# A change to a kernel

A Trainium2 kernel in raw Bass. Each change is traced through the code before it is run; then its result is given, and at the end why.

## The inputs

From the reference program:

~~~python
D_MODEL = 1024
BATCH = 1
SEQ = 1024
DEPTH = 1
DEC_BATCH = 8
DEC_SEQ = 1
PAST_LEN = 8192
PAGE_SIZE = 128
MIX_W = D_MODEL // 2
CHUNK = 128
A_GROUPS = 4
CONV_B = 3
POOL_WINDOWS = (2, 4, 8, 16)
POOL_CTX = 15
CONV_D = 31
N_BRANCH = 4
N_GROUPS_MOE = 4
EXPERTS_PER_GROUP = 8
N_EXPERTS = N_GROUPS_MOE * EXPERTS_PER_GROUP
TOP_K = 2
D_EXPERT = D_MODEL // 4
MOE_BLOCK = 128
EPS = 1e-6
D_IN = 2 * MIX_W + 3 * MIX_W + MIX_W + 2 * MIX_W + N_BRANCH * D_MODEL
SPLITS = (MIX_W, 2 * MIX_W, 3 * MIX_W, 4 * MIX_W, 5 * MIX_W, 6 * MIX_W, 7 * MIX_W, 8 * MIX_W)
kernel_name = 'hybrid_gmlp_conv_pool_conformer_hmoe_step'
~~~

The reference program's inputs, by name, type and shape:

~~~text
x_prompt: float32 [1, 1024, 1024]
x_sample: float32 [8, 1, 1024]
state_conv_b: float32 [1, 8, 2, 512]
state_pool: float32 [1, 8, 15, 512]
state_conv_d: float32 [1, 8, 30, 512]
c_prompt: float32 [1, 1024]
c_sample: float32 [8, 1024]
w_mod: float32 [1, 1024, 6144]
b_mod: float32 [1, 6144]
norm1_g: float32 [1, 1024]
norm2_g: float32 [1, 1024]
w_in: float32 [1, 1024, 8192]
a_ln_g: float32 [1, 512]
a_ln_b: float32 [1, 512]
a_ws: float32 [1, 4, 128, 128]
a_bs: float32 [1, 4, 128]
conv_b_w: float32 [1, 3, 512]
pool_w: float32 [1, 4, 128, 128]
pool_scale: float32 [1, 512]
conv_d_w: float32 [1, 31, 512]
conv_d_b: float32 [1, 512]
d_ln_g: float32 [1, 512]
d_ln_b: float32 [1, 512]
w_branch: float32 [1, 4, 512, 1024]
w_out: float32 [1, 1024, 1024]
w_rg: float32 [1, 1024, 4]
b_rg: float32 [1, 4]
w_re: float32 [1, 1024, 32]
b_re: float32 [1, 32]
w_eg: float32 [1, 32, 1024, 256]
w_eu: float32 [1, 32, 1024, 256]
w_ed: float32 [1, 32, 256, 1024]
final_g: float32 [1024]
~~~

## The kernel

This version passes the check below. Parts that the changes do not touch are left out, as marked.

~~~python
from contextlib import ExitStack
import numpy as np
import concourse.bass as bass
from concourse import mybir
F32 = mybir.dt.float32
F32R = mybir.dt.float32r
I32 = mybir.dt.int32
U32 = mybir.dt.uint32
ALU = mybir.AluOpType
ACT = mybir.ActivationFunctionType
AXX = mybir.AxisListType.X
P = 128
D = 1024
KD = D // P
LP = 1024
NS = 8
T = LP + NS
NT = 3
TT = T // NT
W = 512
KW = W // P
NV = 1 + NS
CD = 31
PC = 15
EPS = 1e-6
SLAB = 2 * D
TILES = LP // P + 1
NE = 32
NG = 4
FE = 256
BLOCKS = 50
MIN_BLOCKS = 18
NPAIR = 24
GUW = KD * 2 * FE
WB = 4
YB = 6
EW = GUW + 2 * D
GLW = CD - 1 + T
SW = T + 32
MIX_PAIRS = {"D": 4, "A": 2, "B": 6, "C": 2}
N_GROUPS = 2 * (sum(MIX_PAIRS.values()) + 4 * KD)
# ... lines 42 to 45 left out
def columns():
    at, where = 0, {}
    for name, n in (("ident", P), ("ones", P), ("cT", KD * 32),
                    ("cbw", 3 * KW), ("cdw", KW * CD), ("cdb", KW), ("dlg", KW), ("dlb", KW), ("pscale", KW),
                    ("ws00", KW), ("bs00", KW), ("st_b", KW * NS * 2), ("poolw", KW * P), ("inv", KW * PC),
                    ("modT", 16 * NV), ("psums", KW * NS), ("dsums", KW * NS), ("stats", 16),
                    ("tail_b", KW * 10), ("tail_p", KW * 23), ("smp", 2 * NS)):
        where[name] = (at, at + n)
        at += n
    return where, at
COLS, SMALL = columns()
LOADED = COLS["modT"][0]
def early_columns():
    at, where = 0, {}
    for name, n in (("wv", KD * W), ("st_d", KW * NS * (CD - 1)), ("st_p", KW * NS * PC), ("alg", W),
                    ("alb", W), ("aws", KW * P), ("abs", KW * P), ("vs", W)):
        where[name] = (at, at + n)
        at += n
    return where, at
ECOLS, _ = early_columns()
EARLY_LOADED = ECOLS["vs"][0]
def routing_columns():
    at, where = 0, {}
    for name, n in (("tri", P), ("iota", NE), ("thr", TILES), ("blocks", BLOCKS), ("after", BLOCKS), ("places", P),
                    ("pair", NPAIR), ("sign", NPAIR),
                    ("tokens", TILES), ("br", NG + NE), ("wr", KD * (NG + NE))):
        where[name] = (at, at + n)
        at += n
    return where, at
R3, R3W = routing_columns()
BE = 150
class Steps:
    def __init__(self, eng, sem):
        self.eng, self.sem, self.n = eng, sem, 0
    def link(self, ins):
        ins.then_inc(self.sem, 1)
        self.n = self.n + 1
        self.eng.wait_ge(self.sem, self.n)
    def loop(self, i, first, per):
        self.base, self.first, self.per = self.n, first, per
        self.n = (i - first) * per + self.base
    def done(self, turns):
        self.n = self.base + turns * self.per
def evacuated(q):
    n = (6 if q % 2 == 0 else 4) + q // 2
    if q >= Q0["C"]:
        n += min(2, (q - Q0["C"]) // 2)
        if q % 2:
            n += min(2, (q - Q0["C"] + 1) // 2)
    return n
def build(nc, A, O):
    ctx = ExitStack()
    with ctx:
        def sem(name):
            return ctx.enter_context(nc.semaphore(name))
        def tensor(name, shape, dtype=F32, where=ctx):
            return where.enter_context(nc.sbuf_tensor(name, shape, dtype))
        sm = tensor("sm", [P, SMALL])
        wts = tensor("wts", [P, 2, TILES])
# ... lines 105 to 108 left out
            we = tensor("we", [P, WB, EW], F32, c3)
            xg = tensor("xg", [P, 2, D], F32, c3)
            xgT = tensor("xgT", [P, 2, KD, P], F32, c3)
# ... lines 112 to 114 left out
            hmT = tensor("hmT", [P, 2, P], F32, c3)
            yb = tensor("yb", [P, 2, D], F32, c3)
            g2r = tensor("g2r", [P, 2, D], F32, c3)
            fg = tensor("fg", [P, D], F32, c3)
            x1 = tensor("x1", [P, YB, D], F32, c3)
            cs = tensor("cs", [P, 8], F32, c3)
        def area(name, width, *holders):
            out = []
            for tensors in holders:
                with ExitStack() as held:
                    out += [tensor(*t, held) for t in tensors]
            tensor(name, [P, width])
            return out
# ... lines 128 to 142 left out
        S = tensor("S", [P, 3 * SW])
        zeros = tensor("zeros", [P, 512])
        m, m_lo = area("area_m", KD * T, [("m", [P, KD * T], F32)], [("m_lo", [P, KD, T], F32R)])
        ps = ctx.enter_context(nc.psum_tensor("ps", [P, 8, 512], F32))
        def c(name):
            a, b = COLS[name]
            return sm[:, a:b]
        def e(name):
            a, b = ECOLS[name]
            return m[:, a:b]
# ... lines 153 to 158 left out
        ident, ones = c("ident"), c("ones")
# ... lines 160 to 192 left out
        def sbf(n, off=0, width=T):
            return S[:, n * SW + off:n * SW + off + width]
        def ln_row(n):
            return G[:, (n % KW) * T:(n % KW + 1) * T]
        def three(ap):
            return ap.rearrange("p (a t) -> p a t", a=NT)
        def pset(s):
            return ps[:, 3 * s:3 * s + 3, 0:TT]
# ... lines 201 to 281 left out
        xg_in = [sem("xg_in0"), sem("xg_in1")]
        we_in = [sem("we_in%d" % j) for j in range(WB)]
        wd_in = [sem("wd_in%d" % j) for j in range(WB)]
        turned = sem("turned")
        xgT_done = sem("xgT_done")
        gu_prod = sem("gu_prod")
        silu_done = sem("silu_done")
        hm_done = sem("hm_done")
        hm_turned = sem("hm_turned")
        hmT_done = sem("hmT_done")
        y_prod = sem("y_prod")
        y_copied = sem("y_copied")
        y_out = [sem("y_out0"), sem("y_out1")]
        gathers = sem("gathers")
        fg_in, g2_in = sem("fg_in"), sem("g2_in")
        y12_in = [sem("y12_in%d" % j) for j in range(TILES)]
        x1_in = [sem("x1_in%d" % j) for j in range(YB)]
        y1_scaled = sem("y1_scaled")
        c_sq_in, c_sq = sem("c_sq_in"), sem("c_sq")
        c_var, c_rstd = sem("c_var"), sem("c_rstd")
        c_normed, c_done = sem("c_normed"), sem("c_done")
        out_st = [sem("out_st%d" % j) for j in range(YB)]
        y12 = we[:, :, :].rearrange("p a n -> p (a n)").rearrange("p (t c n) -> p t c n", c=2, n=D)
        modd = nc.dram_tensor("mod_scratch", (2, P, 512), F32).ap()
        x1d = nc.dram_tensor("x1_scratch", (T, D), F32).ap()
        h2d = nc.dram_tensor("h2_scratch", (T, D), F32).ap()
        yd = nc.dram_tensor("y_scratch", (BLOCKS * P, D), F32).ap()
        def tile_rows(t):
            return (t * P, P) if t < TILES - 1 else (LP, NS)
        def r(name):
            a, b = R3[name]
            return r3[:, a:b]
        def send(sp, t):
            at, n = tile_rows(t)
            sp.wait_ge(c_done, t + 1)
            sp.dma_start(O["y"][at:at + n, :], x1[0:n, t % YB, :]).then_inc(out_st[t % YB], 16)
        def load_x1(sp, t):
            at, n = tile_rows(t)
            sp.dma_start(x1[0:n, t % YB, :], x1d[at:at + n, :]).then_inc(x1_in[t % YB], 16)
        def load_rows(sp, dst, dst_s, vec, done):
            by_vector = modd.rearrange("s (j v) n -> s v j n", v=32)
            halves = slice(2 * (vec % 2), 2 * (vec % 2) + 2)
            two_ = lambda ap: ap.rearrange("p (a n) -> p a n", a=2)
            if dst is not None:
                sp.dma_start(two_(dst), by_vector[vec // 2, 0, halves, :].partition_broadcast(P)).then_inc(done, 16)
            if dst_s is not None:
                sp.dma_start(two_(dst_s), by_vector[vec // 2, 1:NV, halves, :]).then_inc(done, 16)
        def pooled_in(ch):
            return 2 if ch % 2 == 0 else 1
        block = ctx.enter_context(nc.Block())
        @block.sync
        def _(sp):
            sp.dma_start(sm[:, 0:LOADED], A["small"]).then_inc(small_in, 16)
            def load_slab(j):
                sp.dma_start(slab[j], A["w_mod"][j]).then_inc(slab_in[j if j < 8 else j % 4], 16)
# ... lines 337 to 391 left out
            def load_wo(k):
                if k >= 3:
                    for a in range(2):
                        sp.wait_ge(wo_lo_done[a], (k - 1 - a) // 2)
                sp.dma_start(wo_raw[k % 3], A["w_out"][:, k, :]).then_inc(wo_in[k % 3], 16)
            def load_x(t):
                at, n = tile_rows(t)
                sp.dma_start(xt[0:n, t % 2, :], A["x_tok"][at:at + n, :]).then_inc(xt_in[t % 2], 16)
# ... lines 400 to 418 left out
            for t in range(TILES):
                at, n = tile_rows(t)
                sp.wait_ge(x1_done, t + 1)
                sp.dma_start(x1d[at:at + n, :], xt[0:n, t % 2, :]).then_inc(x1_out[t % 2], 16)
                sp.wait_ge(h2_done, t + 1)
                sp.dma_start(h2d[at:at + n, :], h2[0:n, t % 2, :]).then_inc(h2_out[t % 2], 16)
# ... lines 425 to 435 left out
            def load_experts(b, place, wait):
                ex = sp.value_load(block_e[0:1, bass.ds(b, 1)], min_val=0, max_val=NE - 1)
                if wait:
                    sp.wait_ge(gu_prod, b - 3)
                sp.dma_start(we[:, place, 0:GUW], A["w_exp"][bass.ds(ex, 1), :, 0:GUW].rearrange("o p n -> (o p) n")
                             ).then_inc(we_in[place], 16)
                if wait:
                    sp.wait_ge(y_prod, b - 3)
                sp.dma_start(we[:, place, GUW:], A["w_exp"][bass.ds(ex, 1), :, GUW:].rearrange("o p n -> (o p) n")
                             ).then_inc(wd_in[place], 16)
            for b in range(WB):
                if b == 2:
                    sp.wait_ge(gathers, 2)
                    sp.wait_ge(blocks_done, 2)
                load_experts(b, b, False)
            rest = sp.value_load(block_e[0:1, BLOCKS:BLOCKS + 1], min_val=0, max_val=NPAIR - 1)
            with sp.Fori(0, NPAIR // 2 - 1) as j:
                for pair in range(2):
                    with sp.If(2 * j + pair + 2 < rest + 1):
                        for s in range(2):
                            load_experts(4 * j + 4 + 2 * pair + s, 2 * pair + s, True)
            sp.wait_ge(y_zero, 16 * 2 * (BLOCKS - MIN_BLOCKS))
            load_rows(sp, g2r[:, 0, :], g2r[0:NS, 1, :], 3, g2_in)
            sp.dma_start(fg[:, :], A["final_g"]).then_inc(fg_in, 16)
            for t in range(YB):
                load_x1(sp, t)
            for t in range(TILES):
                send(sp, t)
                if t >= 1 and t + YB - 1 < TILES:
                    sp.wait_ge(out_st[t - 1], 16)
                    load_x1(sp, t + YB - 1)
            for j in range(YB):
                sp.wait_ge(out_st[j], 16 * (2 if j + YB < TILES else 1))
            sp.wait_ge(stored, 16 * 7)
        @block.tensor
        def _(pe):
            pe.wait_ge(small_in, 16)
            def mod_slab(j):
                pe.wait_ge(slab_in[j if j < 8 else j % 4], 16 if j < 8 else 16 * (j // 4))
                k = j % KD
                for q in range(4):
                    mmi = pe.matmul(ps[32 * q:32 * q + 32, 7 if j // KD == 2 else 6, :], cT[:, k, :],
                                    slab[j][:, q * 512:(q + 1) * 512], start=(k == 0), stop=(k == KD - 1))
                mmi.then_inc(slab_used, 1)
            for j in range(8):
                mod_slab(j)
                if j == 2:
                    pe.wait_ge(sq_added, KD - 1)
                    for t in range(TILES):
                        at, n = tile_rows(t)
                        mmi = pe.matmul(ps[0:n, 0, t:t + 1], sbf(2, at, n), ones[:, 0:1], start=True, stop=True)
                    mmi.then_inc(sq_prod, 1)
# ... lines 488 to 515 left out
            def group(q, s, before, rh, rl, nk):
                pe.wait_ge(hi_done, q + 1)
                pe.wait_ge(lo_done, q + 1)
                pe.wait_ge(evac[s], before)
                for k in range(nk):
                    for x, (w, rr) in enumerate(((w_hi, rh), (w_hi, rl), (w_lo, rh))):
                        for a in range(NT):
                            mmi = pe.matmul(ps[:, 3 * s + a, 0:TT], w[:, s, k, :], rr[:, k, a, :],
                                            start=(k == 0 and x == 0), stop=(k == nk - 1 and x == 2))
                mmi.then_inc(grp, 1)
            def pairs_of(name, first=0):
                q0 = Q0[name]
                gates = name[0] == "g"
                with pe.Fori(first, MIX_PAIRS.get(name, KD)) as i:
                    group(q0 + 2 * i, 0, evacuated(q0) + i, h3h, h3l, KD)
                    if gates:
                        pe.wait_ge(y_done, KW * (1 + "ABCD".index(name[1])))
                        group(q0 + 2 * i + 1, 1, evacuated(q0 + 1) + i, yh3, yl3, KW)
                    else:
                        group(q0 + 2 * i + 1, 1, evacuated(q0 + 1) + i, h3h, h3l, KD)
# ... lines 536 to 553 left out
            def pool_mix(ch):
                s = ch % 2
                pe.wait_ge(pooled, ch + 1)
                for a in range(NT):
                    mmi = pe.matmul(ps[:, 3 * s + a, 0:TT], poolw[:, ch, :],
                                    sbf(pooled_in(ch), PC + a * TT, TT), start=True, stop=True)
                mmi.then_inc(pool_prod, 1)
            def ln_sums(which):
                pe.wait_ge(evac[1], evacuated(Q0["C"] + 1 + 2 * which) - 1)
                for ch in range(KW):
                    if which == 1:
                        pe.wait_ge(ln_sq, ch + 1)
                    elif ch == 0:
                        pe.wait_ge(ln_in, 1)
                    for a in range(NT):
                        rhs = dc[:, ch, a * TT:(a + 1) * TT] if which == 0 else ln_row(ch + 1)[:, a * TT:(a + 1) * TT]
                        mmi = pe.matmul(ps[:, 3 + a, 0:TT], ones, rhs, start=(ch == 0), stop=(ch == KW - 1))
                    mmi.then_inc(ln_prod, 1)
# ... lines 572 to 604 left out
            def turn_h2(t):
                at, n = tile_rows(t)
                pe.wait_ge(h2_done, t + 1)
                if t:
                    pe.wait_ge(h2T_done, t)
                for k in range(KD):
                    mmi = pe.transpose(ps[:, 4 + k // 4, (k % 4) * P:(k % 4) * P + n],
                                       h2[0:n, t % 2, k * P:(k + 1) * P], ident[0:n, 0:n])
                mmi.then_inc(h2_turned, 1)
            def logits(t):
                at, n = tile_rows(t)
                pe.wait_ge(h2T_done, t + 1)
                if t:
                    pe.wait_ge(logit_read, t)
                else:
                    pe.wait_ge(r3_in, 16)
                for k in range(KD):
                    mmi = pe.matmul(ps[0:n, 6, 0:36], h2T[:, k, 0:n], r("wr").rearrange("p (k n) -> p k n", k=KD)[:, k, :],
                                    start=(k == 0), stop=(k == KD - 1))
                mmi.then_inc(logit_prod, 1)
            MS = MK[:, 2, :].rearrange("p (t e) -> p t e", t=TILES)
            def ranks(t):
                pe.wait_ge(mask_done, min(t + 1, TILES))
                for u in range(min(t + 1, TILES)):
                    mmi = pe.matmul(ps[:, 7, t * NE:(t + 1) * NE], r("tri") if u == t else ones, MS[:, u, :],
                                    start=(u == 0), stop=(u == min(t, TILES - 1)))
                return mmi
# ... lines 632 to 654 left out
            def turn(i, s, first=False):
                b = 2 * i + s
                pe.wait_ge(xg_in[s], 16 * (i + 1))
                if not first:
                    pe.wait_ge(xgT_done, b)
                for k in range(KD):
                    mmi = pe.transpose(ps[:, k // 4, (k % 4) * P:(k % 4 + 1) * P], xg[:, s, k * P:(k + 1) * P], ident)
                mmi.then_inc(turned, 1)
            def turn_hidden(b):
                pe.wait_ge(hm_done, b + 1)
                for f in range(2):
                    mmi = pe.transpose(ps[:, 4, f * P:(f + 1) * P], hm[:, f * P:(f + 1) * P], ident)
                mmi.then_inc(hm_turned, 1)
            def gate_up(b, s, place, loads):
                pe.wait_ge(we_in[place], 16 * loads)
                pe.wait_ge(xgT_done, b + 1)
                wv = we[:, place, 0:KD * 2 * FE].rearrange("p (k n) -> p k n", k=KD)
                for k in range(KD):
                    mmi = pe.matmul(ps[:, 2 + s, :], xgT[:, s, k, :], wv[:, k, :], start=(k == 0), stop=(k == KD - 1))
                mmi.then_inc(gu_prod, 1)
            def down(b, place, loaded, first=False):
                pe.wait_ge(wd_in[place], loaded)
                pe.wait_ge(hmT_done, b + 1)
                if not first:
                    pe.wait_ge(y_copied, b)
                wv = we[:, place, KD * 2 * FE:].rearrange("p (f n) -> p f n", f=2)
                for a in range(2):
                    for f in range(2):
                        mmi = pe.matmul(ps[:, 5 + a, :], hmT[:, f, :], wv[:, f, a * 512:(a + 1) * 512],
                                        start=(f == 0), stop=(f == 1))
                mmi.then_inc(y_prod, 1)
# ... lines 686 to 692 left out
            with pe.Fori(0, NPAIR // 2) as j:
                for p in range(2):
                    i = 2 * j + 1 + p
                    with pe.If(i < rest + 1):
                        for s in range(2):
                            b, place = 4 * j + 2 + 2 * p + s, (2 + 2 * p + s) % WB
                            turn(i + s, 1 - s)
                            turn_hidden(b - 1)
                            gate_up(b, s, place, j + 1 + p)
                            down(b - 1, (place - 1) % WB, 16 * j + 16 + 16 * (p if s else 0))
            turn_hidden(2 * rest + 1)
            with pe.If(odd > 0):
                down(2 * rest + 1, 1, 8 * rest + 16)
            with pe.If(odd < 1):
                down(2 * rest + 1, 3, 8 * rest + 8)
        @block.scalar
        def _(act):
            act.wait_ge(x_in, 16)
            act.wait_ge(small_in, 16)
            for k in range(KD):
                if k >= 2:
                    act.wait_ge(sq_added, max(1, k - 2))
                act.activation(sbf(k % 2), xT[:, k, :], ACT.Square).then_inc(sq_ready, 1)
            act.wait_ge(rstd_in, 1)
            act.activation(st[:, 0:TILES], st[:, 0:TILES], ACT.Sqrt).then_inc(rstd_ready, 1)
            act.wait_ge(wv_in, 16)
            for a in range(2):
                half = slice(a * KD * W // 2, (a + 1) * KD * W // 2)
                act.activation(y_hi[:, half], e("wv")[:, half], ACT.Copy).then_inc(wv_hi, 1)
            act.wait_ge(h_f32, 1)
            act.activation(h_hi[:, :, LP:T], h_f[:, :, LP:T], ACT.Copy).then_inc(h_hi_done, 1)
            for k in range(KD):
                act.activation(h_hi[:, k, 0:LP], xT[:, k, 0:LP], ACT.Identity, bias=modT[:, k, 0:1],
                               scale=modT[:, 8 + k, 0:1]).then_inc(h_hi_done, 1)
            def split_hi(pr, s, wait=True):
                act.wait_ge(raw_in, 16 * (pr + 1))
                if wait:
                    act.wait_ge(grp, 2 * pr + s - 1)
                act.activation(w_hi[:, s, :, :].rearrange("p k n -> p (k n)"), raw[:, s, :], ACT.Copy
                               ).then_inc(hi_done, 1)
            for t in range(TILES):
# ... lines 734 to 740 left out
                act.activation(sbf(s, 0, W)[0:n], ps[0:n, 3 * s, :], ACT.Gelu_apprx_tanh,
                               accum_out=st[0:n, 4 * s:4 * s + 1]).then_inc(evac[s], 1)
                act.wait_ge(v_dve, 2 * t + 1)
                act.activation(sbf(2, 0, W)[0:n], sbf(s, 0, W)[0:n], ACT.Square,
                               accum_out=st[0:n, 4 * s + 1:4 * s + 2]).then_inc(v_act, 1)
                act.wait_ge(v_dve, 2 * t + 2)
                act.activation(st[0:n, 4 * s + 2:4 * s + 3], st[0:n, 4 * s + 2:4 * s + 3], ACT.Sqrt).then_inc(v_act, 1)
# ... lines 748 to 766 left out
            def merged_hi(j):
                act.wait_ge(m_ready, j + 1)
                act.activation(m_hi[:, bass.ds(j, 1), :].rearrange("p o t -> p (o t)"),
                               mm[:, bass.ds(j, 1), :].rearrange("p o t -> p (o t)"), ACT.Copy).then_inc(m_hi_done, 1)
            def gates(name, between=None):
                q0 = Q0[name]
                def pair(i, more=True):
                    act.wait_ge(grp, q0 + 2 * i + 1)
                    act.wait_ge(evac[1], evacuated(q0 + 1) + i)
                    act.activation(three(sbf(0)), pset(0), ACT.Sigmoid).then_inc(evac[0], 1)
                    if more:
                        split_hi(q0 // 2 + i + 1, 0)
                        act.wait_ge(grp, q0 + 2 * i + 2)
                        split_hi(q0 // 2 + i + 1, 1)
# ... lines 781 to 795 left out
            for j in range(3 * KW):
                q, s = Q0["B"] + j, j % 2
                act.wait_ge(grp, q + 1)
                if j % 3 == 0:
                    act.wait_ge(evac[(q - 2) % 2] if j else evac[1], evacuated(q - 2) + 1 if j else evacuated(q - 1) + 1)
                    act.activation(three(sbf(0)), pset(s), ACT.Copy).then_inc(evac[s], 1)
                split_hi(q // 2 + 1, s)
            gates("gB")
            for ch in range(KW):
# ... lines 805 to 808 left out
                else:
                    act.wait_ge(gap_zero, 1)
                act.activation(three(sbf(0, PC)), pset(s), ACT.Copy).then_inc(evac[s], 1)
                split_hi(q // 2 + 1, s)
                if ch == 1:
                    for j in range(KW):
                        act.wait_ge(ln_mean, j + 1)
                        act.activation(ln_row(j + 1), dc[:, j, :], ACT.Square).then_inc(ln_sq, 1)
            act.wait_ge(ln_rstd, 1)
            act.activation(ln_row(1), ln_row(1), ACT.Sqrt).then_inc(ln_rstd, 1)
            def silus():
                for ch in range(KW):
                    act.wait_ge(ln_norm, ch + 1)
                    act.activation(dc[:, ch, :], dc[:, ch, :], ACT.Silu, bias=c("dlb")[:, ch:ch + 1],
                                   scale=c("dlg")[:, ch:ch + 1]).then_inc(ln_y, 1)
            gates("gC", silus)
            act.wait_ge(ln_y, KW)
            act.wait_ge(grp, Q0["gD"])
            for ch in range(KW):
                act.activation(yh[:, ch, :], dc[:, ch, :], ACT.Copy).then_inc(ln_y, 1)
            gates("gD")
            act.wait_ge(grp, N_GROUPS - 1)
            for k in range(KD):
                if k == 2:
                    merged_hi(KD - 1)
                act.wait_ge(wo_in[k % 3], 16 * (k // 3 + 1))
                act.activation(wo_hi[:, k, :], wo_raw[k % 3], ACT.Copy).then_inc(wo_hi_done, 1)
            def normalise(t):
                n, s = tile_rows(t)[1], t % 2
                act.wait_ge(x1_done, t + 1)
                act.activation(sq[0:n, :], xt[0:n, s, :], ACT.Square, accum_out=rt[0:n, 140:141]).then_inc(x1_sq, 1)
                act.wait_ge(x1_var, t + 1)
                act.activation(rt[0:n, 141:142], rt[0:n, 141:142], ACT.Sqrt).then_inc(x1_rstd, 1)
            def h2_columns(t):
                n = tile_rows(t)[1]
                act.wait_ge(h2_turned, t + 1)
                if t:
                    act.wait_ge(logit_prod, t)
                act.activation(h2T[:, :, 0:n].rearrange("p (a k) n -> p a k n", a=2),
                               ps[:, 4:6, :].rearrange("p a (k n) -> p a k n", k=4)[:, :, :, 0:n], ACT.Copy
                               ).then_inc(h2T_done, 1)
            def exponentials(t):
                n = tile_rows(t)[1]
                act.wait_ge(gexp_in, t + 1)
                act.activation(rt[0:n, 60:64], rt[0:n, 0:4], ACT.Exp, bias=rt[0:n, 142:143],
                               accum_out=rt[0:n, 143:144]).then_inc(gexp_done, 1)
                act.wait_ge(eexp_in, t + 1)
                act.activation(rt[0:n, 145:146], rt[0:n, 144:145], ACT.Exp).then_inc(eexp_done, 1)
# ... lines 857 to 867 left out
            def columns_out(b, s, used=True):
                act.wait_ge(turned, b + 1)
                if used:
                    act.wait_ge(gu_prod, b - 1)
                act.activation(xgT[:, s, :, :].rearrange("p (a k) n -> p a (k n)", a=2), ps[:, 0:2, :], ACT.Copy
                               ).then_inc(xgT_done, 1)
            def silu(b, s, used=True):
                act.wait_ge(gu_prod, b + 1)
                if used:
                    act.wait_ge(hm_done, b)
                act.activation(sg[:, :], ps[:, 2 + s, 0:FE], ACT.Silu).then_inc(silu_done, 1)
            def store(b, s):
                act.wait_ge(y_copied, b + 1)
                act.dma_start(yd[bass.ds(b * P, P), :], yb[:, s, :]).then_inc(y_out[s], 16)
            columns_out(0, 0, False)
            columns_out(1, 1, False)
            silu(0, 0, False)
            columns_out(2, 0)
            silu(1, 1)
            store(0, 0)
            with act.Fori(1, NPAIR) as i:
                with act.If(i < rest + 1):
                    for s in range(2):
                        columns_out(2 * i + s + 1, 1 - s)
                        silu(2 * i + s, s)
                        store(2 * i + s - 1, 1 - s)
            store(2 * rest + 1, 1)
            act.wait_ge(y_out[0], 16 * rest + 16)
            act.wait_ge(y_out[1], 16 * rest + 16)
            def scale_y1(t):
                n = tile_rows(t)[1]
                act.wait_ge(y12_in[t], 32)
                act.activation(y12[0:n, t, 0, :], y12[0:n, t, 0, :], ACT.Copy, scale=wts[0:n, 0, t:t + 1]
                               ).then_inc(y1_scaled, 1)
            scale_y1(0)
            for t in range(TILES + 1):
                if t + 1 < TILES:
                    scale_y1(t + 1)
                if t < TILES:
                    n, j = tile_rows(t)[1], t % YB
                    act.wait_ge(c_sq_in, t + 1)
                    act.activation(y12[0:n, t, 0, :], x1[0:n, j, :], ACT.Square, accum_out=cs[0:n, 2 * (t % 2):2 * (t % 2) + 1]
                                   ).then_inc(c_sq, 1)
                if t:
                    n, v = tile_rows(t - 1)[1], 2 * ((t - 1) % 2) + 1
                    act.wait_ge(c_var, t)
                    act.activation(cs[0:n, v:v + 1], cs[0:n, v:v + 1], ACT.Sqrt).then_inc(c_rstd, 1)
                    act.wait_ge(c_rstd, t)
                    x = x1[0:n, (t - 1) % YB, :]
                    act.activation(x, x, ACT.Copy, scale=cs[0:n, v:v + 1]).then_inc(c_normed, 1)
        @block.gpsimd
        def _(pool):
            pool.memset(zeros[:, :], 0.0).then_inc(zeros_ready, 1)
            for a in range(2):
                half = slice(a * KD * W // 2, (a + 1) * KD * W // 2)
                pool.wait_ge(wv_hi, a + 1)
                pool.tensor_tensor(y_lo[:, half], e("wv")[:, half], y_hi[:, half].bitcast(F32), ALU.subtract
                                   ).then_inc(wv_lo, 1)
            for k in range(1, KD, 2):
                pool.wait_ge(h_f32, k + 2)
                pool.wait_ge(h_hi_done, k + 2)
                pool.tensor_tensor(h_lo[:, k, :], h_f[:, k, :], h_hi[:, k, :].bitcast(F32), ALU.subtract
                                   ).then_inc(h_lo_done[1], 1)
            pool.wait_ge(early_in, 16)
            pool.affine_select(out=aws, in_=aws, compare_op=ALU.is_ge, fill=0.0, base=0,
                               pattern=[[0, KW], [1, P]], channel_multiplier=-1).then_inc(masked, 1)
            def split_lo(pr, s, wait=True):
                pool.wait_ge(raw_in, 16 * (pr + 1))
                pool.wait_ge(hi_done, 2 * pr + s + 1)
                if wait:
                    pool.wait_ge(grp, 2 * pr + s - 1)
                pool.tensor_tensor(w_lo[:, s, :, :].rearrange("p k n -> p (k n)"), raw[:, s, :],
                                   w_hi[:, s, :, :].rearrange("p k n -> p (k n)").bitcast(F32), ALU.subtract
                                   ).then_inc(lo_done, 1)
# ... lines 942 to 954 left out
            def gather(i, s, used=True):
                b = 2 * i + s
                if used:
                    pool.wait_ge(turned, b - 1)
                pool.tensor_copy(idx[:, s:s + 1], table[:, bass.ds(b, 1)]).then_inc(idx_done, 1)
                pool.wait_ge(idx_done, b + 1)
                pool.sem_inc(gathers, 1)
                pool.indirect_dma_start(
                    xg[:, s, :], None, h2d, bass.IndirectOffsetOnAxis(ap=idx[:, s:s + 1].bitcast(U32), axis=0)
                ).then_inc(xg_in[s], 16)
            gather(0, 0, False)
            gather(0, 1, False)
            gather(1, 0)
            pool.wait_ge(blocks_done, 2)
            rest = pool.value_load(block_e[0:1, BLOCKS:BLOCKS + 1], min_val=0, max_val=NPAIR - 1)
            with pool.Fori(1, NPAIR) as i:
                with pool.If(i < rest + 1):
                    gather(i, 1)
                    gather(i + 1, 0)
            pool.wait_ge(y_out[0], 16 * rest + 16)
            pool.wait_ge(y_out[1], 16 * rest + 16)
            pool.sem_inc(gathers, 1)
            for t in range(TILES):
                n = tile_rows(t)[1]
                for ch in range(2):
                    j = ch * TILES + t
                    pool.indirect_dma_start(
                        y12[0:n, t, ch, :], None, yd,
                        bass.IndirectOffsetOnAxis(ap=slots[0:n, j:j + 1].bitcast(U32), axis=0)
                    ).then_inc(y12_in[t], 16)
            pool.wait_ge(fg_in, 16)
            for t in range(TILES):
                n, x = tile_rows(t)[1], x1[0:tile_rows(t)[1], t % YB, :]
                pool.wait_ge(c_normed, t + 1)
                pool.tensor_tensor(x, x, fg[0:n, :], ALU.mult).then_inc(c_done, 1)
        @block.vector
        def _(dve):
            steps = Steps(dve, dve_step)
            link = steps.link
            SUB, ADD, MUL = ALU.subtract, ALU.add, ALU.mult
            tt, ts, stt, cp = dve.tensor_tensor, dve.tensor_scalar, dve.scalar_tensor_tensor, dve.tensor_copy
            for k in range(1, KD):
                dve.wait_ge(sq_ready, k + 1)
                if k > 1:
                    dve.wait_ge(sq_added, k - 1)
                tt(sbf(2), sbf(0 if k == 1 else 2), sbf(k % 2), ADD).then_inc(sq_added, 1)
            dve.wait_ge(sq_prod, 1)
            link(dve.memset(st[:, 0:TILES], 1.0))
            link(ts(st[:, 0:TILES - 1], ps[:, 0, 0:TILES - 1], 1.0 / D, EPS, MUL, ADD))
            ts(st[0:NS, TILES - 1:TILES], ps[0:NS, 0, TILES - 1:TILES], 1.0 / D, EPS, MUL, ADD).then_inc(evac[0], 1)
            dve.wait_ge(evac[0], 1)
            dve.reciprocal(st[:, 0:TILES], st[:, 0:TILES]).then_inc(rstd_in, 1)
            dve.wait_ge(rstd_row, 1)
            tt(xT[:, :, LP:T], xT[:, :, LP:T], ps[:, 5, 0:NS].unsqueeze(1).to_broadcast([P, KD, NS]), MUL).then_inc(scaled, 1)
            for k in range(KD):
                tt(xT[:, k, 0:LP].rearrange("p (a n) -> p a n", a=2), xT[:, k, 0:LP].rearrange("p (a n) -> p a n", a=2),
                   ps[:, 3:5, :], MUL).then_inc(scaled, 1)
            def modulation(s, scale):
                R, at = mod_rows[s], slice(scale, scale + 64)
                link(tt(R, ps[:, 7 if s == 2 else 6, :], mod_const[:, s, :], ADD))
                if scale >= 0:
                    link(stt(R[at], R[at], 1.0, mod_const[at, 3, :], ADD, MUL))
                dve.engine_nop().then_inc(mod_ready, 1)
# ... lines 1018 to 1028 left out
            for k in range(KD):
                hk = h_f[:, k, :]
                ts(hk[:, 0:LP], xT[:, k, 0:LP], modT[:, 8 + k, 0:1], modT[:, k, 0:1], MUL, ADD).then_inc(h_f32, 1)
                if k % 2:
                    dve.wait_ge(h_f32, k + 1)
# ... lines 1034 to 1037 left out
            for t in range(TILES):
# ... lines 1039 to 1041 left out
                link(ts(w[:, 3:4], w[:, 0:1], -1.0 / W, None, MUL))
                ts(v, v, w[:, 3:4], None, ADD).then_inc(v_dve, 1)
                dve.wait_ge(v_act, 2 * t + 1)
                link(ts(w[:, 2:3], w[:, 1:2], 1.0 / W, EPS, MUL, ADD))
# ... lines 1046 to 1067 left out
            def split_y(ch, src):
                link(cp(yh[:, ch, :], src))
                tt(yl[:, ch, :], src, yh[:, ch, :].bitcast(F32), SUB).then_inc(y_done, 1)
# ... lines 1071 to 1085 left out
            def tap(ch, l):
                link(stt(dc[:, ch, 0:LP], gl[:, ch, bass.ds(l, LP)], cdw[:, ch, bass.ds(l, 1)], dc[:, ch, 0:LP],
                         MUL, ADD))
            def first_tap(ch):
                link(ts(dc[:, ch, 0:LP], gl[:, ch, 0:LP], cdw[:, ch, 0:1], c("cdb")[:, ch:ch + 1], MUL, ADD))
                link(stt(dc[:, ch, LP:T], gl[:, ch, GLW - NS:GLW], cdw[:, ch, CD - 1:CD], dsums[:, ch, :], MUL, ADD))
                link(ts(dc[:, ch, LP:T], dc[:, ch, LP:T], c("cdb")[:, ch:ch + 1], None, ADD))
# ... lines 1093 to 1107 left out
            def merged_lo(j):
                dve.wait_ge(m_hi_done, j + 1)
                one = lambda ap: ap[:, bass.ds(j, 1), :].rearrange("p o t -> p (o t)")
                tt(one(m_lo), one(mm), one(m_hi).bitcast(F32), SUB).then_inc(m_lo_done, 1)
            def gates(name, chunks=(), between=None):
                for ch in chunks:
                    first_tap(ch)
# ... lines 1115 to 1166 left out
            dve.wait_ge(ln_prod, KW)
            ts(three(ln_row(0)), pset(1), 1.0 / W, None, MUL).then_inc(evac[1], 1)
            X = PC + LP
            for ch in range(KW):
# ... lines 1171 to 1186 left out
                link(cp(tail_p[:, ch, :], x0[:, LP:LP + PC + NS]))
                stt(p[:, X:X + NS], p[:, X:X + NS], 1.0 / width, x0[:, X:X + NS], MUL, SUB).then_inc(pooled, 1)
                if ch == 0:
                    dve.wait_ge(evac[1], evacuated(Q0["C"] + 1))
# ... lines 1191 to 1193 left out
                o = sbf(3 - pooled_in(ch))
                ts(three(o), pset(s), c("pscale")[:, ch:ch + 1], None, MUL).then_inc(evac[s], 1)
                dve.wait_ge(evac[s], evacuated(q + 2) - (1 if ch == 1 else 0))
                split_y(ch, o)
                if ch == 1:
                    dve.wait_ge(ln_prod, 2 * KW)
                    ts(three(ln_row(1)), pset(1), 1.0 / W, EPS, MUL, ADD).then_inc(evac[1], 1)
                    dve.wait_ge(evac[1], evacuated(q + 2))
                    dve.reciprocal(ln_row(1), ln_row(1)).then_inc(ln_rstd, 1)
            dve.wait_ge(y_done, 3 * KW)
            dve.engine_nop().then_inc(tails_p, 1)
            def normalise():
                dve.wait_ge(ln_mean, KW)
                dve.wait_ge(ln_rstd, 2)
                for ch in range(KW):
                    tt(dc[:, ch, :], dc[:, ch, :], ln_row(1), MUL).then_inc(ln_norm, 1)
# ... lines 1210 to 1224 left out
            def residual(t):
                n, s = tile_rows(t)[1], t % 2
                R = rows if t < TILES - 1 else rows_s
# ... lines 1228 to 1231 left out
                if t >= 2:
                    dve.wait_ge(h2_out[s], 16 * (t // 2))
                    dve.wait_ge(h2_turned, t - 1)
                tt(two(h2[0:n, s, :]), ps[0:n, 2 * s:2 * s + 2, :], two(R[0:n, 0, :]), MUL).then_inc(o_read, 1)
                dve.wait_ge(o_read, t + 1)
                dve.wait_ge(xt_in[s], 16 * (t // 2 + 1))
# ... lines 1238 to 1245 left out
            def route(t):
# ... lines 1247 to 1255 left out
                link(cp(z[:, 56:57], zi[:, 0:1]))
                ts(z[:, 142:143], z[:, 48:49], -1.0, None, MUL).then_inc(gexp_in, 1)
                link(ts(z[:, 116:120], r("iota")[0:n, 0:NG], z[:, 56:57], None, ALU.is_equal))
                link(tt(z[:, 64:96].rearrange("p (g e) -> p g e", g=NG), z[:, 4:36].rearrange("p (g e) -> p g e", g=NG),
# ... lines 1260 to 1287 left out
            link(dve.tensor_reduce(expert, cmp_[:, 0:NE], AXX, ADD))
            ts(expert, expert, float(NE - 1), None, ALU.min).then_inc(expert_in, 1)
            link(tt(base, end, nb, SUB))
            rank = cmp_[:, 0:TILES * NE].rearrange("p (t e) -> p t e", t=TILES)
# ... lines 1292 to 1318 left out
            link(cp(block_e[:, BLOCKS + 1:BLOCKS + 2], rt[:, BE + 2:BE + 3]))
            ts(slots[:, :], slot, float(P), None, MUL).then_inc(blocks_done, 1)
            dve.wait_ge(table_done, 1)
            dve.wait_ge(blocks_done, 2)
            rest = dve.value_load(block_e[0:1, BLOCKS:BLOCKS + 1], min_val=0, max_val=NPAIR - 1)
            def hidden(b, s):
                dve.wait_ge(silu_done, b + 1)
                tt(hm[:, :], ps[:, 2 + s, FE:2 * FE], sg[:, :], MUL).then_inc(hm_done, 1)
            def hidden_columns(b):
                dve.wait_ge(hm_turned, b + 1)
                cp(hmT[:, :, :].rearrange("p f n -> p (f n)"), ps[:, 4, 0:2 * P]).then_inc(hmT_done, 1)
            def copy_y(b, i, s, used=True):
                dve.wait_ge(y_prod, b + 1)
                if used:
                    dve.wait_ge(y_out[s], 16 * i)
                cp(two(yb[:, s, :]), ps[:, 5:7, :]).then_inc(y_copied, 1)
            hidden(0, 0)
            hidden_columns(0)
# ... lines 1337 to 1339 left out
            hidden(2, 0)
            copy_y(1, 0, 1, False)
            hidden_columns(2)
            hidden(3, 1)
            copy_y(2, 1, 0)
            with dve.Fori(2, NPAIR) as i:
                with dve.If(i < rest + 1):
                    hidden_columns(2 * i - 1)
                    hidden(2 * i, 0)
                    copy_y(2 * i - 1, i - 1, 1)
                    hidden_columns(2 * i)
                    hidden(2 * i + 1, 1)
                    copy_y(2 * i, i, 0)
            hidden_columns(2 * rest + 1)
            copy_y(2 * rest + 1, rest, 1)
            dve.wait_ge(g2_in, 32)
            def combine(t):
                n, j = tile_rows(t)[1], t % YB
                a, b_, x = y12[0:n, t, 0, :], y12[0:n, t, 1, :], x1[0:n, j, :]
                dve.wait_ge(y1_scaled, t + 1)
                dve.wait_ge(y12_in[t], 32)
                link(stt(b_, b_, wts[0:n, 1, t:t + 1], a, MUL, ADD))
                link(tt(b_, b_, g2r[0:n, 0 if t < TILES - 1 else 1, :], MUL))
                dve.wait_ge(x1_in[j], 16 * (t // YB + 1))
                tt(x, x, b_, ADD).then_inc(c_sq_in, 1)
            def last_norm(t):
                n = tile_rows(t)[1]
                total, rstd = (cs[0:n, 2 * (t % 2) + a:2 * (t % 2) + a + 1] for a in range(2))
                dve.wait_ge(c_sq_in, t + 1)
                dve.wait_ge(c_sq, t + 1)
                link(ts(rstd, total, 1.0 / D, EPS, MUL, ADD))
                dve.reciprocal(rstd, rstd).then_inc(c_var, 1)
            for t in range(TILES + 1):
                if t < TILES:
                    combine(t)
                if t:
                    last_norm(t - 1)
def kernel(**inputs):
    import concourse.bacc as bacc
    from concourse.bass_utils import run_bass_kernel_spmd
    a = {k: np.asarray(v) for k, v in inputs.items()}
    f = np.float32
    def chan(x, n):
        x = np.moveaxis(x, -1, 0)
        return np.moveaxis(x.reshape((n, P) + x.shape[1:]), 0, 1)
    def kmaj(w):
        return w.reshape(-1, P, w.shape[1]).transpose(1, 0, 2)
    def rep(x):
        return np.broadcast_to(x.reshape(1, -1), (P, x.size))
    def fill(where, width, parts):
        out = np.zeros((P, width), f)
        for name, x in parts.items():
            lo, hi = where[name]
            out[:, lo:hi] = np.asarray(x).reshape(P, hi - lo)
        return out
    x = np.concatenate([a["x_prompt"][0], a["x_sample"][:, 0]], axis=0)
    cc = np.concatenate([a["c_prompt"], a["c_sample"]], axis=0)
# ... lines 1397 to 1406 left out
        ident=eye, ones=np.ones((P, P), f), cT=cT, cbw=np.moveaxis(chan(a["conv_b_w"][0], KW), 2, 1), cdw=chan(a["conv_d_w"][0], KW),
# ... lines 1408 to 1414 left out
    def cols(first, n=P):
        return w_in[:, :, first:first + n].reshape(P, -1)
    u, gb, gc, xin, pin, ga, gg = (x_ * W for x_ in (0, 2, 3, 4, 5, 6, 7))
    order = []
    for ch in range(KW):
        order += [gg + ch * P, ga + ch * P]
    order += [u + ch * P for ch in range(KW)]
    for ch in range(KW):
# ... lines 1423 to 1454 left out
    A = {k: nc.dram_tensor(k, v.shape, mybir.dt.from_np(v.dtype), kind="ExternalInput").ap() for k, v in arrays.items()}
    O = {k: nc.dram_tensor("out_" + k, v, F32, kind="ExternalOutput").ap() for k, v in shapes.items()}
# ... lines 1457 to 1459 left out
    def rows_of(tail):
        return tail.transpose(2, 1, 0).reshape(tail.shape[2], W)
    tb, tp, td = (rows_of(o[k]) for k in ("tail_b", "tail_p", "tail_d"))
    def state(keep, tail):
        return np.concatenate([keep, tail[-NS:, None, :]], axis=1)[None]
# ... lines 1465 to 1467 left out
~~~

## The check

Each version is built for the chip and then run in the instruction-level simulator with its race detector on. The run must end, and the outputs must be finite and agree with the reference within bounds. A version can fail by a data race, a semaphore race, a deadlock, NaN or inf, wrong values, a read of memory that it has not written, or a refusal by the build. The simulator fills memory that was never written with NaN and refuses most reads of bytes that still belong to an earlier tile.

## Change 1, to the kernel above

~~~diff
--- before.py
+++ after.py
@@ -296,10 +296,10 @@
         fg_in, g2_in = sem("fg_in"), sem("g2_in")
         y12_in = [sem("y12_in%d" % j) for j in range(TILES)]
         x1_in = [sem("x1_in%d" % j) for j in range(YB)]
-        y1_scaled = sem("y1_scaled")
+        y_mixed = sem("y_mixed")
         c_sq_in, c_sq = sem("c_sq_in"), sem("c_sq")
         c_var, c_rstd = sem("c_var"), sem("c_rstd")
-        c_normed, c_done = sem("c_normed"), sem("c_done")
+        diag_done, c_done = sem("diag_done"), sem("c_done")
         out_st = [sem("out_st%d" % j) for j in range(YB)]
         y12 = we[:, :, :].rearrange("p a n -> p (a n)").rearrange("p (t c n) -> p t c n", c=2, n=D)
         modd = nc.dram_tensor("mod_scratch", (2, P, 512), F32).ap()
@@ -311,13 +311,19 @@
         def r(name):
             a, b = R3[name]
             return r3[:, a:b]
+        def x1_tile(t):
+            n = tile_rows(t)[1]
+            return x1[0:n, t, :] if t < YB else we[0:n, WB - 1, (t - YB) * D:(t - YB + 1) * D]
+        def diag(choice, t):
+            j = choice * TILES + t
+            return xgT[:, j // KD, j % KD, :] if j < 2 * KD else hmT[:, j - 2 * KD, :]
         def send(sp, t):
             at, n = tile_rows(t)
             sp.wait_ge(c_done, t + 1)
-            sp.dma_start(O["y"][at:at + n, :], x1[0:n, t % YB, :]).then_inc(out_st[t % YB], 16)
+            sp.dma_start(O["y"][at:at + n, :], x1_tile(t)).then_inc(out_st[t % YB], 16)
         def load_x1(sp, t):
             at, n = tile_rows(t)
-            sp.dma_start(x1[0:n, t % YB, :], x1d[at:at + n, :]).then_inc(x1_in[t % YB], 16)
+            sp.dma_start(x1_tile(t), x1d[at:at + n, :]).then_inc(x1_in[t % YB], 16)
         def load_rows(sp, dst, dst_s, vec, done):
             by_vector = modd.rearrange("s (j v) n -> s v j n", v=32)
             halves = slice(2 * (vec % 2), 2 * (vec % 2) + 2)
@@ -459,11 +465,13 @@
             sp.dma_start(fg[:, :], A["final_g"]).then_inc(fg_in, 16)
             for t in range(YB):
                 load_x1(sp, t)
+            sp.wait_ge(y_out[0], 16 * rest + 16)
+            sp.wait_ge(y_out[1], 16 * rest + 16)
+            for t in range(YB, TILES):
+                sp.wait_ge(x1_in[t % YB], 16)
+                load_x1(sp, t)
             for t in range(TILES):
                 send(sp, t)
-                if t >= 1 and t + YB - 1 < TILES:
-                    sp.wait_ge(out_st[t - 1], 16)
-                    load_x1(sp, t + YB - 1)
             for j in range(YB):
                 sp.wait_ge(out_st[j], 16 * (2 if j + YB < TILES else 1))
             sp.wait_ge(stored, 16 * 7)
@@ -705,6 +713,19 @@
                 down(2 * rest + 1, 1, 8 * rest + 16)
             with pe.If(odd < 1):
                 down(2 * rest + 1, 3, 8 * rest + 8)
+            def mix(t):
+                n = tile_rows(t)[1]
+                pe.wait_ge(y12_in[t], 32)
+                if t >= 4:
+                    pe.wait_ge(c_sq_in, t - 3)
+                for a in range(2):
+                    for ch in range(2):
+                        mmi = pe.matmul(ps[0:n, 2 * (t % 4) + a, :], diag(ch, t)[0:n, 0:n],
+                                        y12[0:n, t, ch, a * 512:(a + 1) * 512], start=(ch == 0), stop=(ch == 1))
+                mmi.then_inc(y_mixed, 1)
+            pe.wait_ge(diag_done, 1)
+            for t in range(TILES):
+                mix(t)
         @block.scalar
         def _(act):
             act.wait_ge(x_in, 16)
@@ -894,27 +915,15 @@
             store(2 * rest + 1, 1)
             act.wait_ge(y_out[0], 16 * rest + 16)
             act.wait_ge(y_out[1], 16 * rest + 16)
-            def scale_y1(t):
-                n = tile_rows(t)[1]
-                act.wait_ge(y12_in[t], 32)
-                act.activation(y12[0:n, t, 0, :], y12[0:n, t, 0, :], ACT.Copy, scale=wts[0:n, 0, t:t + 1]
-                               ).then_inc(y1_scaled, 1)
-            scale_y1(0)
             for t in range(TILES + 1):
-                if t + 1 < TILES:
-                    scale_y1(t + 1)
                 if t < TILES:
-                    n, j = tile_rows(t)[1], t % YB
+                    n, at = tile_rows(t)[1], 2 * (t % 4)
                     act.wait_ge(c_sq_in, t + 1)
-                    act.activation(y12[0:n, t, 0, :], x1[0:n, j, :], ACT.Square, accum_out=cs[0:n, 2 * (t % 2):2 * (t % 2) + 1]
-                                   ).then_inc(c_sq, 1)
+                    act.activation(y12[0:n, t, 0, :], x1_tile(t), ACT.Square, accum_out=cs[0:n, at:at + 1]).then_inc(c_sq, 1)
                 if t:
-                    n, v = tile_rows(t - 1)[1], 2 * ((t - 1) % 2) + 1
+                    n, v = tile_rows(t - 1)[1], 2 * ((t - 1) % 4) + 1
                     act.wait_ge(c_var, t)
                     act.activation(cs[0:n, v:v + 1], cs[0:n, v:v + 1], ACT.Sqrt).then_inc(c_rstd, 1)
-                    act.wait_ge(c_rstd, t)
-                    x = x1[0:n, (t - 1) % YB, :]
-                    act.activation(x, x, ACT.Copy, scale=cs[0:n, v:v + 1]).then_inc(c_normed, 1)
         @block.gpsimd
         def _(pool):
             pool.memset(zeros[:, :], 0.0).then_inc(zeros_ready, 1)
@@ -982,11 +991,6 @@
                         y12[0:n, t, ch, :], None, yd,
                         bass.IndirectOffsetOnAxis(ap=slots[0:n, j:j + 1].bitcast(U32), axis=0)
                     ).then_inc(y12_in[t], 16)
-            pool.wait_ge(fg_in, 16)
-            for t in range(TILES):
-                n, x = tile_rows(t)[1], x1[0:tile_rows(t)[1], t % YB, :]
-                pool.wait_ge(c_normed, t + 1)
-                pool.tensor_tensor(x, x, fg[0:n, :], ALU.mult).then_inc(c_done, 1)
         @block.vector
         def _(dve):
             steps = Steps(dve, dve_step)
@@ -1352,28 +1356,38 @@
                     copy_y(2 * i, i, 0)
             hidden_columns(2 * rest + 1)
             copy_y(2 * rest + 1, rest, 1)
+            for ch in range(2):
+                for t in range(TILES):
+                    n = tile_rows(t)[1]
+                    last = ts(diag(ch, t)[0:n, 0:n], ident[0:n, 0:n], wts[0:n, ch, t:t + 1], None, MUL)
+            last.then_inc(diag_done, 1)
             dve.wait_ge(g2_in, 32)
+            dve.wait_ge(fg_in, 16)
             def combine(t):
-                n, j = tile_rows(t)[1], t % YB
-                a, b_, x = y12[0:n, t, 0, :], y12[0:n, t, 1, :], x1[0:n, j, :]
-                dve.wait_ge(y1_scaled, t + 1)
-                dve.wait_ge(y12_in[t], 32)
-                link(stt(b_, b_, wts[0:n, 1, t:t + 1], a, MUL, ADD))
-                link(tt(b_, b_, g2r[0:n, 0 if t < TILES - 1 else 1, :], MUL))
-                dve.wait_ge(x1_in[j], 16 * (t // YB + 1))
-                tt(x, x, b_, ADD).then_inc(c_sq_in, 1)
+                n = tile_rows(t)[1]
+                y, x = y12[0:n, t, 1, :], x1_tile(t)
+                dve.wait_ge(y_mixed, t + 1)
+                link(tt(two(y), ps[0:n, 2 * (t % 4):2 * (t % 4) + 2, :], two(g2r[0:n, 0 if t < TILES - 1 else 1, :]), MUL))
+                dve.wait_ge(x1_in[t % YB], 16 * (t // YB + 1))
+                tt(x, x, y, ADD).then_inc(c_sq_in, 1)
             def last_norm(t):
-                n = tile_rows(t)[1]
-                total, rstd = (cs[0:n, 2 * (t % 2) + a:2 * (t % 2) + a + 1] for a in range(2))
-                dve.wait_ge(c_sq_in, t + 1)
+                n, at = tile_rows(t)[1], 2 * (t % 4)
+                total, rstd = (cs[0:n, at + a:at + a + 1] for a in range(2))
                 dve.wait_ge(c_sq, t + 1)
                 link(ts(rstd, total, 1.0 / D, EPS, MUL, ADD))
                 dve.reciprocal(rstd, rstd).then_inc(c_var, 1)
-            for t in range(TILES + 1):
+            def finish(t):
+                n, at = tile_rows(t)[1], 2 * (t % 4)
+                x = x1_tile(t)
+                dve.wait_ge(c_rstd, t + 1)
+                stt(x, x, cs[0:n, at + 1:at + 2], fg[0:n, :], MUL, MUL).then_inc(c_done, 1)
+            for t in range(TILES + 2):
                 if t < TILES:
                     combine(t)
-                if t:
+                if 1 <= t <= TILES:
                     last_norm(t - 1)
+                if t >= 2:
+                    finish(t - 2)
 def kernel(**inputs):
     import concourse.bacc as bacc
     from concourse.bass_utils import run_bass_kernel_spmd
~~~

### Trace

1. The diff, hunk by hunk.
   - Semaphores: `y_mixed` and `diag_done` replace `y1_scaled` and `c_normed`.
   - `x1_tile(t)`: tiles 0..5 in `x1`, tiles 6..8 in `we[:, 3, ...]`. `diag(choice, t)`: 18 matrices of 128×128 in `xgT` and `hmT`. `send` and `load_x1` use `x1_tile`.
   - Sync: waits for both `y_out`, then loads tiles 6..8, then sends all tiles.
   - Tensor: `mix(t)` writes PSUM banks `2 * (t % 4)` and the next.
   - Scalar: `scale_y1` and the final scaling copy go; `cs` is rotated over 4 pairs of columns.
   - GpSimd: the `fg` multiplication goes.
   - Vector: 18 diagonals, a new `combine`, `last_norm`, and a new `finish`.

2. Extents in `we`. `GUW` = 8·2·256 = 4096 and `EW` = 6144 = 6·D. `y12` takes 9·2·1024 = 18432 elements of the flattened `we`, which is exactly 3·6144, so it fills places 0..2 and stops where place 3 begins. Tiles 6, 7, 8 take 0..3071 of place 3, inside 6144. No overlap with the gathers.

3. Can the load of tile 6 overwrite expert weights still in use at place 3? Sync waits `y_out[0]` and `y_out[1]` at `16 * rest + 16`. There are 2·rest+2 blocks, rest+1 on each parity, so that value is every store. The store of block 2·rest+1 waits `y_copied`, which follows `y_prod` of the last `down`; PE matmuls complete in program order, so all earlier `gate_up` and `down` reads are finished. Expert loads beyond the last block do not exist: the `If(2 * j + pair + 2 < rest + 1)` ends at pair `rest`, and each loaded block is consumed after `we_in` and `wd_in`. `rest` is already a sync register value. Closed.

4. Counts on `x1_in`. Load 6 goes out after `sp.wait_ge(x1_in[t % YB], 16)`, so slot 0 goes 0→16→32 with one transfer in flight at a time. `combine(0)` wants 16, which only load 0 can supply; `combine(6)` wants 16·2 = 32. The Trainium skill's DMA page warns that two transfers sharing one semaphore can satisfy an intermediate wait; here the wait between them prevents it. On `out_st[0]`, sends 0 and 6 can now be in flight together, but the only wait left is the final one at 32, the complete sum of both. Slots 3..5 want 16. Neither is a semaphore race.

5. Diagonal indices. j runs 0..8 for choice 0 and 9..17 for choice 1. j = 8 is `xgT[:, 1, 0, :]`, j = 15 is `xgT[:, 1, 7, :]`, j = 16 and 17 are `hmT[:, 0, :]` and `hmT[:, 1, :]`. All are distinct and in range. The last tile writes and reads only `[0:8, 0:8]`, so old contents of the rest are never used. `ident` is still being used by the transposes of this phase, so it holds its data; `wts` keeps the names and indices of the removed readers (its writer in `route` is partly left out).

6. Who else touches `xgT` when Vector writes the diagonals? The scalar loop at i = rest, s = 1 runs `columns_out(2 * i + s + 1, 1 - s)`: block 2·rest+2, one beyond the last, writing `xgT` slot 0. No `gate_up` consumes that block, so is this write ordered before the diagonals? On ScalarE it precedes `silu(2*rest+1, 1)`. The Trainium skill's TensorE page calls the ScalarE queue strict FIFO, and the silu's increment fires at completion. `hidden(2*rest+1)` waits for that `silu_done`; on Vector it precedes `copy_y(2*rest+1)` and then the diagonals. The extra write is therefore ordered. PE reads of both slots finish before the `y_prod` that `copy_y` waited for, and so do `down`'s reads of `hmT`. Closed by `dve.wait_ge(silu_done, b + 1)` and `dve.wait_ge(y_prod, b + 1)`.

7. Does `last.then_inc(diag_done, 1)` cover the other 17 writes? They are Vector instructions before it on the strict FIFO, with disjoint outputs and no dependence on one another. PE waits `diag_done` 1 before the first `mix`. Closed.

8. PSUM at the entry to `mix`. Banks 0 and 1 were last read by that extra `columns_out`, banks 2 and 3 by `silu` and `hidden`, bank 4 by `hidden_columns`, 5 and 6 by `copy_y`. ScalarE's reads precede `silu_done`; Vector's precede the diagonals on its own queue. Thus `diag_done` orders all of them. Bank 7 belonged to routing, long consumed before the block table was formed.

9. PSUM reuse. t = 0..3 use bank pairs 0-1, 2-3, 4-5, 6-7. t = 4 returns to 0-1 after `c_sq_in` ≥ 1, the end of `combine(0)`, whose linked first instruction read that pair. t = 8 waits `c_sq_in` ≥ 5, that is `combine(4)`, the last user of 0-1. Each bank has one group, `start` on ch 0 and `stop` on ch 1, 512 fp32 columns: legal, and no group shares a bank with another open one.

10. Values of `mix`. lhsT is diagonal n×n, rhs is `y12[0:n, t, ch, half]`, so the sum is w0·y0 + w1·y1 per row, matching the removed scaling and `stt`. Both gathers are covered by `y12_in[t]` ≥ 32. Could zeros meet NaN rows? Only rows 0:n are contracted, all gathered. Operands are fp32 as in `gate_up`.

11. `combine`: the linked multiplication writes `y12[t, 1]` after `y_mixed` ≥ t+1, so PE has read it. It has one PSUM input and one SBUF input, both allowed. The add follows the link. ScalarE's Square then overwrites `y12[t, 0]` after `c_sq_in`, which implies `y_mixed`; the removed `y12_in` wait is thereby covered.

12. `cs` rotation: four pairs fill the 8 columns. Tile 4 reuses columns 0 and 1. Its Square waits `combine(4)`, after `last_norm(0)` in trip 1 and `finish(0)` in trip 2 on Vector. `last_norm(4)` writes column 1 in trip 5, after `finish(0)`. No hazard. The dropped `c_sq_in` wait is implied by `c_sq`.

13. Progress. Trip 0 of Vector: `combine(0)`. Trip 1: `combine(1)`, then `last_norm(0)` on `c_sq` 1. Trip 2: `combine(2)`, `last_norm(1)`, `finish(0)` on `c_rstd` 1, which ScalarE raises in its trip 1 after Square(1) and `c_var` 1. Middle trip 5: `finish(3)` needs `c_rstd` 4 from ScalarE trip 4, which needs `c_var` 4, from Vector trip 4. Last: trip 9 does `last_norm(8)` and `finish(7)`; trip 10 does `finish(8)` on `c_rstd` 9 after `c_var` 9. PE needs only `combine(t-4)`, and tile 6's load needs only `y_out`. No cycle.

14. `finish`: (x·rstd)·fg, both tensor inputs in SBUF starting at partition 0. Vector now waits `fg_in` 16 itself, replacing GpSimd's wait. `c_rstd` orders ScalarE's read of x and the sqrt before it. `c_done` reaches 9; `send` wants t+1. No buffer is reloaded after sending, so the removed `out_st` waits are not needed.

15. Weighing: no fault stands. The riskiest new access is the diagonal write into `xgT` slot 0 beside the surplus `columns_out`; `hidden`'s wait on `silu_done` closes it. The small remaining risk is in left-out lines and the detector's treatment of transitive order. The forecast is a pass.

Verdict before the run: it passes the check (chance of passing: 88 in 100).

### Result

The version passed the check. It also gave the right result on a Trainium2 chip.

## Why change 1 passed

A near version failed with a semaphore race:

~~~text
SemaphoreRace: DVE (I-6378) waits for semaphore $235 x1_in0 >= 16, which can be met by SP (I-647) (incremented it to 16) and also by SP (I-659) (incremented it to 32): on hardware the wait may pass after either.
~~~

From that version to this one:

~~~diff
--- before.py
+++ after.py
@@ -469,4 +469,5 @@
             sp.wait_ge(y_out[1], 16 * rest + 16)
             for t in range(YB, TILES):
+                sp.wait_ge(x1_in[t % YB], 16)
                 load_x1(sp, t)
             for t in range(TILES):
~~~

The riskiest change is that `load_x1` for tiles 6, 7 and 8 now follows the first six loads with no send between. Tiles 0 and 6 share `x1_in[0]`, and `combine(0)` waits for 16 on it.

The kept line is `sp.wait_ge(x1_in[t % YB], 16)`: load 6 is issued only after load 0 has delivered its full 16, so 16 can mean only tile 0, and `combine(6)` asks for 32.

The near version lacks that line. Its message says DVE waits for `x1_in0 >= 16`, which SP (I-647), to 16, and SP (I-659), to 32, can both meet; those are likely loads 0 and 6, and the wait that of `combine(0)`. The two `y_out` waits stay in it, but they count stores to `yd`, not loads of `x1`.

Before the change, load 6 came after `send` of tile 0, hence after its `c_done`, and after `sp.wait_ge(out_st[t - 1], 16)`; that protected the count.

The rule is in the message, and the Trainium skill's DMA page gives the ground: a DMA's engines finish independently, so two in flight on one semaphore can fill a count before the first has landed. The near version on a chip: not run.

The trace in hindsight. The forecast was right. Step 4 decided it: it named `sp.wait_ge(x1_in[t % YB], 16)` and the sequence 0, 16, 32, which is what the near version's failure turns on. Step 13 is false in "tile 6's load needs only `y_out`": it also needs `x1_in[0]` at 16. It is false too in "PE needs only `combine(t-4)`": `mix` also waits for `y12_in[t]` and `diag_done`. Neither adds a cycle. Step 5 rested on the partly left-out `route` for the writer of `wts`, and step 8 on unprinted lines for bank 7. The passes show no harm from either, nor from the surplus `columns_out` of step 6.

To carry over. When loads that share a completion semaphore are moved earlier, away from the consumer waits that spaced them, check that the next load on that semaphore is still ordered after the consumer's wait, or else after the first load's full count, as with a wait for it on the issuing queue.
